# A change to a kernel

A Trainium2 kernel in Tile. Each change is traced through the code before it is run; then its result is given, and at the end why.

## The inputs

From the reference program:

~~~python
D_MODEL = 2048
BATCH = 1
SEQ = 512
DEPTH = 1
NSA_WIDTH = D_MODEL // 2
GLA_WIDTH = D_MODEL - NSA_WIDTH
MIX_WIDTH = NSA_WIDTH + GLA_WIDTH
NSA_HEAD_DIM = 64
NSA_HEADS = NSA_WIDTH // NSA_HEAD_DIM
NSA_KV_HEADS = 4
NSA_Q_PER_KV = NSA_HEADS // NSA_KV_HEADS
CMP_BLOCK = 32
CMP_STRIDE = 16
SEL_BLOCK = 64
N_SEL = 16
WINDOW = 512
N_BRANCH = 3
GLA_HEADS = 4
GLA_DV = GLA_WIDTH // GLA_HEADS
GLA_DK = GLA_DV // 2
GLA_GATE_RANK = 16
GLA_GATE_NORM = 16.0
GLA_CHUNK = 64
N_GROUPS = 4
EXPERTS_PER_GROUP = 8
N_EXPERTS = N_GROUPS * EXPERTS_PER_GROUP
TOP_K = 2
EXPERT_FF = D_MODEL // 4
MOE_BLOCK = 128
EPS = 1e-6
NEG = -1e30
FORCE = 1e30
IN_SPLITS = (NSA_HEADS * NSA_HEAD_DIM,
             2 * N_BRANCH * NSA_KV_HEADS * NSA_HEAD_DIM,
             N_BRANCH * NSA_HEADS,
             GLA_HEADS * GLA_DK,
             GLA_HEADS * GLA_DK,
             GLA_HEADS * GLA_DV,
             GLA_HEADS * GLA_DV,
             GLA_GATE_RANK)
~~~

The reference program's inputs, by name, type and shape:

~~~text
x: float32 [1, 512, 2048]
c: float32 [1, 2048]
w_ada: float32 [1, 2048, 12288]
b_ada: float32 [1, 12288]
norm1_w: float32 [1, 2048]
w_in: float32 [1, 2048, 5696]
cmp_pos_k: float32 [1, 32, 64]
cmp_w1_k: float32 [1, 2048, 64]
cmp_w2_k: float32 [1, 64, 64]
cmp_pos_v: float32 [1, 32, 64]
cmp_w1_v: float32 [1, 2048, 64]
cmp_w2_v: float32 [1, 64, 64]
gla_w_gate2: float32 [1, 16, 512]
gla_b_gate: float32 [1, 512]
gla_norm_w: float32 [1, 256]
w_out: float32 [1, 2048, 2048]
norm2_w: float32 [1, 2048]
w_router_group: float32 [1, 2048, 4]
b_router_group: float32 [1, 4]
w_router_expert: float32 [1, 2048, 32]
b_router_expert: float32 [1, 32]
w_expert_gate: float32 [1, 32, 2048, 512]
w_expert_up: float32 [1, 32, 2048, 512]
w_expert_down: float32 [1, 32, 512, 2048]
norm_f_w: float32 [2048]
~~~

## The kernel

This version passes the check below. Parts that the changes do not touch are left out, as marked.

~~~python
from contextlib import ExitStack
import concourse.bass as bass
import concourse.tile as tile
from concourse import mybir
from concourse.bass import ds
from concourse._compat import with_exitstack
F32 = mybir.dt.float32
F32R = mybir.dt.float32r
BF = mybir.dt.bfloat16
I32 = mybir.dt.int32
U8 = mybir.dt.uint8
AF = mybir.ActivationFunctionType
OP = mybir.AluOpType
AX = mybir.AxisListType
PSUM = bass.MemoryType.PSUM
DRAM = bass.MemoryType.DRAM
S = 512
D = 2048
NT = S // 128
KT = D // 128
EPS = 1e-6
FAR = -1e33
BIG = 3e38
NE = 32
FF = 512
CAPS = (32, 64)
NSMALL = 16
WARM = 6
O_Q, O_KC, O_VC, O_KS, O_VS, O_KW, O_VW = 0, 1024, 1280, 1536, 1792, 2048, 2304
O_GATE, O_GQ, O_GK, O_GV, O_OG, O_LR = 2560, 2608, 3120, 3632, 4656, 5680
@with_exitstack
def block_kernel(ctx, tc, a, out, dbg=None, stop=None):
    nc = tc.nc
    dbg = dbg or {}
    def dump(name, ap):
        if name in dbg:
            nc.sync.dma_start(dbg[name], ap)
# ... lines 38 to 41 left out
    consts = ctx.enter_context(tc.tile_pool(name="consts", bufs=1))
    big = ctx.enter_context(tc.tile_pool(name="big", bufs=1))
    ring = ctx.enter_context(tc.tile_pool(name="ring", bufs=4))
    dram = ctx.enter_context(tc.tile_pool(name="dram", bufs=1, space=DRAM))
    def raw_tile(shape):
        return ring.tile(shape, F32, name="raw")
    ident = consts.tile([128, 128], F32, name="ident")
    ones = consts.tile([128, 128], F32, name="ones")
    mhalf = consts.tile([128, 8], F32, name="mhalf")
    colv = consts.tile([128, 70], F32, name="colv")
    bada = consts.tile([128, 96], F32, name="bada")
    modc = consts.tile([128, 6, KT], F32, name="modc")
    csil = consts.tile([128, KT], F32, name="csil")
    s1 = consts.tile([128, KT], F32, name="s1")
    w2c = consts.tile([128, KT], F32, name="w2c")
    colp = consts.tile([128, 4, 12], F32, name="colp")
    modp = consts.tile([128, 2, 4, 4], F32, name="modp")
    w2p = consts.tile([128, 4, 4], F32, name="w2p")
# ... lines 60 to 62 left out
    nc.gpsimd.affine_select(ident, ident, pattern=[[1, 128]], compare_op=OP.not_equal,
                            fill=1.0, base=0, channel_multiplier=-1)
    def rsqrt_small(dst, src, shape, mul):
        p, f = shape
        nc.vector.tensor_scalar(dst, src, mul, EPS, op0=OP.mult, op1=OP.add)
        nc.gpsimd.tensor_tensor(dst, dst, mhalf[:p, :f], OP.pow)
    def two_parts(name, shape):
        return [[big.tile([128, *shape], F32R, name=f"{name}{w}{n}", tag=f"{w}{n}") for n in range(4)]
                for w in ("hi", "lo")]
    hthi, htlo = two_parts("ht", (4, S))
    P1 = ExitStack()
    psA = P1.enter_context(tc.tile_pool(name="psA", bufs=1, space=PSUM))
    def pj():
        return psA.tile([128, 512], F32, name="pj", bufs=2)
    def sc():
        return psA.tile([128, 512], F32, name="sc", bufs=3)
    def pt():
        return psA.tile([128, 512], F32, name="pt", bufs=2)
    def pv():
        return psA.tile([128, 512], F32, name="pv", bufs=1)
    wsp = P1.enter_context(tc.tile_pool(name="wsp", bufs=4))
    PA = ExitStack()
    accp = PA.enter_context(tc.tile_pool(name="accp", bufs=5))
    st = ExitStack()
    stp = st.enter_context(tc.tile_pool(name="stp", bufs=1))
    xnT = stp.tile([128, KT, S], F32, name="xnT")
    vrow = stp.tile([70, 128], F32, name="vrow")
    brow = stp.tile([96, 128], F32, name="brow")
# ... lines 91 to 97 left out
    prow4 = stp.tile([12, 512], F32, name="prow4")
    nc.scalar.dma_start(prow4[0:8], a["b_ada"][0, 3 * D:5 * D].rearrange("(a b) -> a b", b=512))
    nc.scalar.dma_start(prow4[8:12], a["norm2_w"][0].rearrange("(a b) -> a b", b=512))
    ps = pt()
    nc.tensor.transpose(ps[:, 0:70], vrow, ident[:70, :70])
    nc.vector.tensor_copy(colv, ps[:, 0:70])
    ps = pt()
    nc.tensor.transpose(ps[:, 0:96], brow, ident[:96, :96])
    nc.vector.tensor_copy(bada, ps[:, 0:96])
    ps = pt()
# ... lines 108 to 111 left out
    def ada_macs(q, k0, nk, ps=None):
        w = 128 * nk
        nr = 16 // nk
        acc = accp.tile([128, 512], F32, name="acc")[:, 0:w]
        c0 = q * D + 128 * k0
# ... lines 117 to 134 left out
    def ada_sums(q, accs):
        ps = pt()
        for c in range(4):
            nc.tensor.matmul(ps[32 * c:32 * c + 32], ones[:, 0:32], accs[c], start=True, stop=True)
        row = accp.tile([128, 512], F32, name="acc")
# ... lines 140 to 153 left out
    def ada_two(k0, nk):
        cols = slice(k0, k0 + nk)
        for q in (1, 0):
# ... lines 157 to 159 left out
            row = accp.tile([128, 512], F32, name="acc")[:, 0:128 * nk]
# ... lines 161 to 168 left out
    def ada_steps(q):
        accs = []
        for cc in range(4):
            accs.append((yield from ada_macs(q, 4 * cc, 4)))
        ada_sums(q, accs)
        if q == 4:
            nc.vector.scalar_tensor_tensor(w2c, modc[:, 4, :], 1.0, colv[:, 32:48], op0=OP.add, op1=OP.mult)
            nc.vector.scalar_tensor_tensor(w2p.rearrange("p n j -> p j n"), modp[:, 1].rearrange("p n j -> p j n"), 1.0,
                                           colp[:, :, 8:12], op0=OP.add, op1=OP.mult)
    def run(gen):
        while True:
            try:
                next(gen)
            except StopIteration as e:
                return e.value
    ss1 = stp.tile([128, NT], F32, name="ss1")
    r1 = stp.tile([128, NT], F32, name="r1")
    xts = []
    for i in range(NT):
        xt = raw_tile([128, D])
        nc.sync.dma_start(xt, x[i * 128:(i + 1) * 128, :])
        xts.append(xt)
    for i in range(NT):
        sq = stp.tile([128, D], F32, name="sq")
        nc.scalar.activation(sq, xts[i], AF.Square, accum_out=ss1[:, i:i + 1])
        rsqrt_small(r1[:, i:i + 1], ss1[:, i:i + 1], (128, 1), 1.0 / D)
        dg = stp.tile([128, 128], F32, name="dg", bufs=2)
# ... lines 196 to 204 left out
    def proj_load(parts):
        raw = raw_tile([128, KT, 128])
        n = 0
        for c0, m in parts:
            nc.sync.dma_start(raw[:, :, n:n + m], w_in[:, c0:c0 + m].rearrange("(k p) c -> p k c", p=128))
            n += m
        return raw
    first = [pj(), pj(), sc(), sc(), sc(), pv()]
    chunks = [(0, 4), (4, 4), (8, 4), (12, 4)]
    run(ada_two(*chunks[0]))
    for ci, (k0, nk) in enumerate(chunks):
        k1 = k0 + nk
        steps = 2 * chunks[ci + 1][1] if k1 < KT else 0
        nxt = ada_two(*chunks[ci + 1]) if steps else iter(())
        nc.vector.scalar_tensor_tensor(s1[:, k0:k1], modc[:, 1, k0:k1], 1.0, colv[:, 16 + k0:16 + k1],
                                       op0=OP.add, op1=OP.mult)
        rkv = stp.tile([128, 4, 512], F32, name="rkv", bufs=2)
        nc.sync.dma_start(rkv[:, 0:nk], w_in[128 * k0:128 * k1, O_KC:O_KC + 512].rearrange("(k p) c -> p k c", p=128))
        rks = stp.tile([128, 4, 256], F32, name="rks", bufs=2)
        for b0, c0 in ((0, O_KS), (128, O_VS)):
# ... lines 225 to 231 left out
        for bi in range(6):
            src = rkv[:, 0:nk, 128 * bi:128 * bi + 128] if bi < 4 else \
                rks[:, 0:nk, 128 * (bi - 4):128 * (bi - 4) + 128]
            hi = wsp.tile([128, 4, 128], F32R, name="whi")
            lo = wsp.tile([128, 4, 128], F32R, name="wlo")
# ... lines 237 to 245 left out
        for _ in nxt:
# ... lines 247 to 257 left out
    def ada_some(n):
        ada_owed[0] += n
        while ada_owed[0] >= 1:
            ada_owed[0] -= 1
            next(ada_rest, None)
    PW = ExitStack()
    wk = PW.enter_context(tc.tile_pool(name="wk", bufs=1))
    def proj(parts, raw=None):
        raw = raw or proj_load(parts)
        n = sum(m for _, m in parts)
        ps = pj()
        for p in range(4):
            hi = wsp.tile([128, 4, 128], F32R, name="whi")
            lo = wsp.tile([128, 4, 128], F32R, name="wlo")
# ... lines 272 to 281 left out
    mixd = dram.tile([KT, 128, S], F32, name="mixd")
    base = wk.tile([128, 512], F32, name="base")
# ... lines 284 to 287 left out
    cdist = wk.tile([128, NT, 32], F32, name="cdist")
# ... lines 289 to 294 left out
    rowok = wk.tile([128, 1], F32, name="rowok")
# ... lines 296 to 298 left out
    kcbd = [wk.tile([128, 64], F32, name=f"kcbd{g}") for g in range(4)]
    vcbd = [wk.tile([128, 128], F32, name=f"vcbd{g}") for g in range(4)]
# ... lines 301 to 303 left out
    def compress_shift(banks):
        a2s = []
        for pair in range(2):
            ps = banks[pair]
            for hf in range(2):
                a2 = wk.tile([128, 528], F32, name="a2", tag="s", bufs=4)
# ... lines 310 to 317 left out
    def compress_in(a2s, w1, w2, pos):
        w1t = []
        for hh in range(2):
            t = wk.tile([128, 8, 64], F32, name="cw1", tag="PT", bufs=4)
            nc.scalar.dma_start(t, w1[1024 * hh:1024 * hh + 1024].rearrange("(j p) c -> p j c", p=128))
            w1t.append(t)
        w2t = wk.tile([64, 64], F32, name="cw2", tag="cw2", bufs=2)
        nc.scalar.dma_start(w2t, w2)
        prow = wk.tile([16, 128], F32, name="cpr", tag="cpr")
        nc.scalar.dma_start(prow, pos.rearrange("(j two) d -> j (two d)", two=2))
        ps = pt()
        nc.tensor.transpose(ps[:, 0:16], prow, ident[:16, :16])
        pcol = wk.tile([128, 16], F32, name="cpc", tag="cpc", bufs=2)
        nc.vector.tensor_copy(pcol, ps[:, 0:16])
        blk = raw_tile([128, 16, 4, 32])
# ... lines 333 to 341 left out
    def compress(which, blk, w1t, w2t):
        ps = pt()
        for j in range(16):
            nc.tensor.matmul(ps[0:64, 0:128], w1t[j // 8][:, j % 8], blk[:, j], start=(j == 0), stop=(j == 15))
        u = wk.tile([64, 128], F32, name="cu", tag="pc", bufs=2)
        t = wk.tile([64, 128], F32, name="ct", tag="pc", bufs=2)
# ... lines 348 to 351 left out
        nc.scalar.activation(t, t, AF.Tanh, scale=0.7978845608028654)
        nc.vector.tensor_scalar(t, t, 1.0, 0.5, op0=OP.add, op1=OP.mult)
        nc.vector.tensor_mul(u, u, t)
        ps = pt()
# ... lines 356 to 373 left out
    glr = wk.tile([128, 512], F32, name="glr")
    nc.gpsimd.memset(glr, 0.0)
    sg = wk.tile([128, NT, 48], F32, name="sg")
    wg2 = wk.tile([128, 512], F32, name="wg2")
# ... lines 378 to 380 left out
    ps = pt()
# ... lines 382 to 386 left out
    ptc = wk.tile([128, 512], F32, name="ptc")
    nc.gpsimd.memset(ptc, 0.0)
    def k_split(ps):
        his, los = [], []
        for hf in range(2):
            h = slice(64 * hf, 64 * hf + 64)
            o = slice(64 - 64 * hf, 128 - 64 * hf)
            hi = wk.tile([128, 512], F32R, name="khi", tag="k", bufs=8)
            lo = wk.tile([128, 512], F32R, name="klo", tag="k", bufs=8)
# ... lines 396 to 402 left out
    def v_tok(ps):
        vt = wk.tile([128, 512], F32, name="vt", tag="vt", bufs=1)
        nc.scalar.copy(vt, ps)
        p2 = pt()
        for i in range(NT):
            nc.tensor.transpose(p2[:, i * 128:(i + 1) * 128], vt[:, i * 128:(i + 1) * 128], ident)
        v = wk.tile([128, NT, 128], F32, name="v", tag="v", bufs=4)
        nc.scalar.copy(v, p2.rearrange("p (i c) -> p i c", i=NT))
        return v
# ... lines 412 to 424 left out
    for pair in range(2):
        if pair:
            K = [k_split(proj([(o + 128, 128)])) for o in (O_KS, O_KW)]
            V = [v_tok(proj([(o + 128, 128)])) for o in (O_VS, O_VW)]
        else:
            K, V = [KS0, KW0], [VS0, VW0]
        for j in range(4 * pair, 4 * pair + 4):
# ... lines 432 to 434 left out
            qn = wk.tile([128, 512], F32, name="qn", tag="qn", bufs=1)
            nc.scalar.activation(qn, ps, AF.Copy, scale=0.125)
            qh = [wk.tile([128, 512], F32R, name=f"q2{r}", tag="q2", bufs=6) for r in range(2)]
            ql = wk.tile([128, 512], F32R, name="ql", tag="s", bufs=4)
# ... lines 439 to 444 left out
            for r in range(2):
                s_ = wk.tile([128, 512], F32, name="strip", tag="strip", bufs=2)
                nc.vector.tensor_scalar(s_, base, slope[2 * j + r], None, op0=OP.mult)
                strips.append(s_)
            cst = wk.tile([128, NT, 2, 32], F32, name="cst", tag="cst", bufs=1)
# ... lines 450 to 455 left out
            pc = wk.tile([128, 8, 32], F32, name="pc", tag="pc", bufs=2)
            sm = wk.tile([128, 16], F32, name="csm", tag="csm", bufs=2)
# ... lines 458 to 476 left out
            for i in range(NT):
                W = 128 * (i + 1)
                WN = max(W, 256)
                for br in range(2):
                    mx = wk.tile([128, 8], F32, name="mx", tag="mx", bufs=4)
                    ss = []
                    for r in range(2):
# ... lines 484 to 488 left out
                        s_ = wk.tile([128, 512], F32, name="s", tag="s", bufs=4)
# ... lines 490 to 502 left out
                    for r in range(2):
# ... lines 504 to 511 left out
                        p_ = wk.tile([128, 512], F32, name="PT", tag="PT", bufs=4)
# ... lines 513 to 521 left out
            mo = wk.tile([128, 512], F32, name="mo", tag="s", bufs=4)
# ... lines 523 to 530 left out
    jm = wk.tile([128, 32], F32, name="jm")
    im = wk.tile([128, 32], F32, name="im")
    pcol = wk.tile([128, 1], I32, name="pcol")
    irow = wk.tile([128, 32], I32, name="irow")
# ... lines 535 to 537 left out
    jrow = wk.tile([128, 32], I32, name="jrow")
    xrow = wk.tile([128, 32], I32, name="xrow")
    nc.vector.tensor_tensor(jrow, pcol.to_broadcast([128, 32]), irow, OP.bitwise_xor)
    masks = {}
    for m in (16, 8, 4, 2, 1, 0):
        mk = wk.tile([128, 32], F32, name=f"mk{m}")
# ... lines 544 to 554 left out
        mu = wk.tile([128, 32], U8, name=f"mu{m}")
        nc.vector.tensor_copy(mu, mk)
        masks[m] = mu
    def gt(name, tag="k", bufs=8, shape=(128, 512)):
        return wk.tile(list(shape), F32, name=name, tag=tag, bufs=bufs)
    def mix_load(q):
        nk = 4 if q < 3 else 2
        mr = raw_tile([128, 4, S])
        nc.sync.dma_start(mr[:, 0:nk], mixd[4 * q:4 * q + nk].rearrange("k p t -> p k t"))
        return q, mr, nk
    def wo_load(n, q):
        wt = raw_tile([128, 4, 512])
        nc.sync.dma_start(wt, w_out[512 * q:512 * q + 512, 512 * n:512 * n + 512].rearrange("(k p) c -> p k c", p=128))
        return wt
    for h in range(4):
        ps = pt()
# ... lines 571 to 573 left out
        nc.scalar.activation(z, ps, AF.Identity, bias=colv[:, 66 + h:67 + h])
        nc.scalar.activation(e, z, AF.Abs)
        nc.scalar.activation(e, e, AF.Exp, scale=-1.0)
        nc.scalar.activation(e, e, AF.Ln, bias=1.0)
# ... lines 578 to 584 left out
        ps = proj([(O_GQ + 128 * h, 128)])
        gq = gt("gq", "q2", 6)
        nc.scalar.activation(gq, ps, AF.Copy, scale=128.0 ** -0.5)
        ps = proj([(O_GK + 128 * h, 128)])
        gk = gt("gk", "q2", 6)
        nc.scalar.copy(gk, ps)
        AT = gt("at", "PT", 4, (128, NT, 128))
# ... lines 592 to 640 left out
        nc.scalar.activation(eb, b, AF.Exp, scale=0.0625)
# ... lines 642 to 647 left out
        nc.scalar.activation(kx, kx, AF.Exp, scale=-0.0625)
        nc.vector.tensor_mul(kx, kx, gk)
        ps = pt()
# ... lines 651 to 655 left out
        for hf in range(2):
            ps = proj([(O_GV + 256 * h + 128 * hf, 128)])
            vt = wk.tile([128, 512], F32, name="gvt", tag="vt", bufs=1)
# ... lines 659 to 701 left out
        on = []
# ... lines 703 to 718 left out
        for hf in range(2):
            mo = wk.tile([128, 512], F32, name="mo", tag="s", bufs=4)
# ... lines 721 to 727 left out
    for _ in ada_rest:
# ... lines 729 to 734 left out
    RS = ExitStack()
    x1p = RS.enter_context(tc.tile_pool(name="x1p", bufs=1, side="right"))
    mp = RS.enter_context(tc.tile_pool(name="mp", bufs=1, side="right"))
    x1 = x1p.tile([128, NT, D], F32, name="x1")
    def mix_split(q, mr, nk):
        for k in range(nk):
            kt = 4 * q + k
            nc.scalar.copy(mhi[kt // 4][:, kt % 4], mr[:, k])
            (nc.gpsimd if k == 3 else nc.vector).tensor_tensor(mlo[kt // 4][:, kt % 4], mr[:, k], mhi[kt // 4][:, kt % 4].bitcast(F32),
                                                               OP.subtract)
    def row_chunk(col, n, pool, tag, bufs, psum):
        ps = psum()
        for j in range(4):
            nc.tensor.transpose(ps[:, 128 * j:128 * j + 128],
                                col[:, 4 * n + j:4 * n + j + 1].to_broadcast([128, 128]), ident)
        r = pool.tile([128, 512], F32, name=tag, tag=tag, bufs=bufs)
        nc.scalar.copy(r, ps)
        return r
    lgc = consts.tile([128, 36], F32, name="lgc")
    wr2 = mp.tile([128, KT, 36], F32, name="wr2")
    def sm(name, shape, dt=F32, tag=None):
        return mp.tile(list(shape), dt, name=name, tag=tag or name)
    def wo_products(kt, i, hl):
        ts = slice(128 * i, 128 * i + 128)
        nc.tensor.matmul(pso[i], mhi[kt // 4][:, kt % 4, ts], hl[0], start=(kt == 0), stop=False)
        nc.tensor.matmul(pso[i], mhi[kt // 4][:, kt % 4, ts], hl[1], start=False, stop=False)
        nc.tensor.matmul(pso[i], mlo[kt // 4][:, kt % 4, ts], hl[0], start=False, stop=(kt == KT - 1))
    ada_rest = ada_steps(5)
    ssp = sm("ssp", (128, NT, 4))
    r2 = sm("r2", (128, NT))
# ... lines 765 to 767 left out
    for n in range(4):
        cs = slice(512 * n, 512 * n + 512)
# ... lines 770 to 774 left out
        for q in range(4):
# ... lines 776 to 786 left out
            for k in range(4):
                hi = wsp.tile([128, 512], F32R, name="ohi", tag="whi")
                lo = wsp.tile([128, 512], F32R, name="olo", tag="wlo")
# ... lines 790 to 810 left out
        for i in range(NT):
# ... lines 812 to 815 left out
            jk = mp.tile([128, 512], F32, name="jk", tag="xe", bufs=3)
            nc.scalar.activation(jk, x1[:, i, cs], AF.Square, accum_out=ssp[:, i, n:n + 1])
            if n == 3:
# ... lines 819 to 821 left out
                for j in range(4):
                    c = 512 * n + 128 * j
                    nc.tensor.transpose(ps[:, 128 * j:128 * j + 128], x1[:, i, c:c + 128], ident)
                zT = mp.tile([128, 512], F32, name="zT", tag="xe", bufs=3)
                zc = nc.scalar.copy(zT, ps)
                for j in range(4):
                    nc.tensor.matmul(plg[0:36, 128 * i:128 * i + 128], wr2[:, 12 + j], zT[:, 128 * j:128 * j + 128],
                                     start=False, stop=(j == 3), skip_group_check=True)
                lgT = mp.tile([36, 128], F32, name="lgT", tag="lgT", bufs=2)
                nc.vector.tensor_copy(lgT, plg[0:36, 128 * i:128 * i + 128])
# ... lines 832 to 836 left out
        for j in range(4 if n < 3 else 0):
# ... lines 838 to 841 left out
            zT = mp.tile([128, 512], F32, name="zT", tag="xe", bufs=3)
            nc.scalar.copy(zT, ps)
            nc.tensor.matmul(plg[0:36], wr2[:, 4 * n + j], zT, start=(n == 0 and j == 0), stop=False,
                             skip_group_check=True)
    dump("x1", x1)
    dump("modc2", modc)
    h2h, h2l = [None] * 4, [None] * 4
    def h2_chunk(n):
        cs = slice(512 * n, 512 * n + 512)
        h2h[n] = big.tile([128, NT, 512], F32R, name=f"h2h{n}", tag=f"hi{n}")
        h2l[n] = big.tile([128, NT, 512], F32R, name=f"h2l{n}", tag=f"lo{n}")
        for i in range(NT):
            src = x1[:, i, cs].rearrange("t (p j) -> t j p", j=4)
            hi = h2h[n][:, i].rearrange("t (j p) -> t j p", j=4)
            lo = h2l[n][:, i].rearrange("t (j p) -> t j p", j=4)
            nc.scalar.activation(hi, src, AF.Copy, scale=r2[:, i:i + 1])
            nc.vector.scalar_tensor_tensor(lo, src, r2[:, i:i + 1], hi.bitcast(F32), op0=OP.mult, op1=OP.subtract)
    h2_chunk(0)
    with tc.issue_after(tr.ins):
        ps2 = sc()
        for _ in range(WARM):
# ... lines 863 to 869 left out
    iot = sm("iot", (128, 128))
    nc.gpsimd.iota(iot, pattern=[[1, 128]], base=1, channel_multiplier=0, allow_small_or_imprecise_dtypes=True)
    c8 = sm("c8", (128, 8))
    nc.gpsimd.iota(c8, pattern=[[-1, 8]], base=8, channel_multiplier=0, allow_small_or_imprecise_dtypes=True)
    def first_max(dst, src, n, m, tmp):
        nc.vector.tensor_reduce(m, src, axis=AX.X, op=OP.max)
        nc.vector.tensor_tensor(dst, src, m[:, :, None].to_broadcast([128, n, 8]), OP.is_equal)
        nc.vector.tensor_tensor(dst, dst, c8[:, None, :].to_broadcast([128, n, 8]), OP.mult)
        nc.vector.tensor_reduce(tmp, dst, axis=AX.X, op=OP.max)
        nc.vector.tensor_tensor(dst, dst, tmp[:, :, None].to_broadcast([128, n, 8]), OP.is_equal)
    def onehot(places, cols):
        G = mp.tile([128, NT, 128], F32R, name="G", tag="G", bufs=2)
        for c0, cn, s0, sn in cols:
            ins = nc.vector.tensor_tensor(G[:, :, s0:s0 + cn * sn].rearrange("p i (e s) -> p i e s", e=cn),
                                          iot[:, None, None, 0:sn].to_broadcast([128, NT, cn, sn]),
                                          places[:, :, c0:c0 + cn, None].to_broadcast([128, NT, cn, sn]), OP.is_equal)
        return G, ins
    o1 = sm("o1", (128, NT, 40))
# ... lines 888 to 905 left out
    ps = pt()
# ... lines 907 to 914 left out
    pos1 = sm("pos1", (128, NT, NE))
# ... lines 916 to 919 left out
    nc.vector.tensor_copy(cntc, ps[0:NE, 160:161])
    dump("pos1", pos1)
    G0, g_ins = onehot(pos1, [(0, 2, 0, 64)])
    t4 = sm("t4", (128, NT, 4))
# ... lines 924 to 939 left out
    W_ = sm("W_", (128, NT, NE))
# ... lines 941 to 951 left out
    LM = ExitStack()
    lm = LM.enter_context(tc.tile_pool(name="lm", bufs=1))
    psB = LM.enter_context(tc.tile_pool(name="psB", bufs=2, space=PSUM))
    def pB(tag):
        return psB.tile([128, 512], F32, name=tag, tag=tag)
    g2b = []
    def gate_rows():
        for n in range(4):
            ps = pB("pst")
            for j in range(4):
                nc.tensor.transpose(ps[:, 128 * j:128 * j + 128],
                                    modc[:, 5, 4 * n + j:4 * n + j + 1].to_broadcast([128, 128]), ident)
            r = lm.tile([128, 512], F32, name=f"g2b{n}")
            nc.scalar.copy(r, ps)
            g2b.append(r)
    count = [0]
    def wtile():
        count[0] += 1
        early = {8: ("yz",) * 4, 9: ("yz", "T", "aT", "sg")}.get(count[0])
        if early:
            return [mp.tile([128, 512], F32, name="we", tag=t, bufs=5 if t == "yz" else 1) for t in early]
        if (count[0] - 2 * (count[0] > 9)) % 7 in (2, 4, 6):
            t = lm.tile([128, 4, 512], F32, name="raw2", bufs=3)
        else:
            t = raw_tile([128, 4, 512])
        return t
    wg_, wu_, wd_ = a["w_expert_gate"][0], a["w_expert_up"][0], a["w_expert_down"][0]
    def one(w, e):
        return w[ds(e, 1) if not isinstance(e, int) else slice(e, e + 1)]
    def load_in(w, e, n):
        t = wtile()
        src = one(w, e)[:, 512 * n:512 * n + 512].rearrange("o (p k) c -> p (o k) c", k=4)
        if isinstance(t, list):
            for k in range(4):
                nc.sync.dma_start(t[k], src[:, k])
            return t
        nc.sync.dma_start(t, src)
        return [t[:, k] for k in range(4)]
    def load_down(e, kk, hf):
        t = wtile().rearrange("p (k c) f -> p k (c f)", k=2)
        nc.sync.dma_start(t, one(wd_, e)[:, 256 * kk:256 * kk + 256, 1024 * hf:1024 * hf + 1024].rearrange(
            "o (k p) c -> p (o k) c", p=128))
        return t
    class Block:
        def __init__(self, experts, G, GW, cuts=((0, 512),)):
            self.experts, self.G, self.GW, self.cuts = experts, G, GW, cuts
            self.unit = min(sn for _, _, sn in experts)
            self.parts = [(x, s0 + u) for x, (_, s0, sn) in enumerate(experts) for u in range(0, sn, self.unit)]
            self.xe, self.xt, self.y = {}, {}, {}
        def gather(self, n, i):
            if i == 0:
                self.pg = pB("pst")
            nc.tensor.matmul(self.pg, self.G[:, i], h2h[n][:, i], start=(i == 0), stop=False)
            ins = nc.tensor.matmul(self.pg, self.G[:, i], h2l[n][:, i], start=False, stop=(i == NT - 1))
            if i == NT - 1:
                self.xe[n] = mp.tile([128, 512], F32, name="xe", tag="xe", bufs=3)
                nc.scalar.copy(self.xe[n], self.pg)
            return ins
        def turn(self, n):
            ps = pB("pst")
            xe = self.xe.pop(n)
            for j in range(4):
                ins = nc.tensor.transpose(ps[:, 128 * j:128 * j + 128], xe[:, 128 * j:128 * j + 128], ident)
            xt = self.xt[n] = mp.tile([128, 4, 128], F32, name="xt", tag="xT", bufs=3)
            for j in range(4):
                nc.scalar.activation(xt[:, j], ps[:, 128 * j:128 * j + 128], AF.Identity, scale=w2p[:, n, j:j + 1],
                                     bias=modp[:, 0, n, j:j + 1])
            return ins
        def gate_up(self, n, which):
            if n == 0 and which == 0:
                self.gu = pB("pgu"), pB("pgu")
            wts = [load_in((wg_, wu_)[which], e, n) for e, _, _ in self.experts]
            u = self.unit
            for k in range(4):
                for x, s0 in self.parts:
                    ins = nc.tensor.matmul(self.gu[which][s0:s0 + u], self.xt[n][:, k, s0:s0 + u], wts[x][k],
                                           start=(n == 0 and k == 0), stop=(n == 3 and k == 3))
            if n == 3 and which:
                self.sg = mp.tile([128, 512], F32, name="sg_", tag="sg", bufs=1)
                nc.scalar.activation(self.sg, self.gu[0], AF.Silu)
                nc.vector.tensor_mul(self.sg, self.sg, self.gu[1])
            return ins
        def weights(self):
            ps = pB("pst")
            for i in range(NT):
                ins = nc.tensor.transpose(ps[:, 128 * i:128 * i + 128], self.GW[:, i], ident)
            self.T = mp.tile([128, 512], F32R, name="T", tag="T", bufs=1)
            nc.vector.tensor_scalar(self.T, ps, 0.0, None, op0=OP.is_gt)
            jk = mp.tile([128, 512], F32, name="jk2", tag="xe", bufs=3)
            self.ws = mp.tile([128, 1], F32, name="ws", tag="ws", bufs=2)
            nc.scalar.activation(jk, ps, AF.Copy, accum_out=self.ws)
            return ins
        def turn_up(self):
            ps = pB("pst")
            for j in range(4):
                ins = nc.tensor.transpose(ps[:, 128 * j:128 * j + 128], self.sg[:, 128 * j:128 * j + 128], ident)
            self.aT = mp.tile([128, 4, 128], F32, name="aT", tag="aT", bufs=1)
            nc.scalar.copy(self.aT, ps.rearrange("p (j s) -> p j s", j=4))
            return ins
        def down(self, hf, kk):
# ... lines 1052 to 1055 left out
            for c in range(2):
# ... lines 1057 to 1061 left out
                if kk == 1:
                    n = 2 * hf + c
                    for c0, cn in self.cuts if n == 3 else ((0, 512),):
                        ys, yh, yl = (mp.tile([128, 512], dt, name="y", tag="yz", bufs=5)[:, 0:cn] for dt in (F32, F32R, F32R))
# ... lines 1066 to 1071 left out
        def scatter(self, n, i):
            for c0, cn, yh, yl in self.y[n]:
                ps = pB("pss")[:, 0:cn]
                nc.tensor.matmul(ps, self.T[:, 128 * i:128 * i + 128], yh, start=True, stop=False)
                ins = nc.tensor.matmul(ps, self.T[:, 128 * i:128 * i + 128], yl, start=False, stop=True)
                nc.vector.tensor_add(x1[:, i, c0:c0 + cn], x1[:, i, c0:c0 + cn], ps)
            return ins
    at = [None]
    def then(step, *args):
        if at[0] is None:
            at[0] = step(*args)
        else:
            with tc.issue_after(at[0].ins):
                at[0] = step(*args)
    def run_block(blk, prev, begin_next):
        for n in range(4):
            then(blk.gate_up, n, 0)
            if n < 3:
                before_gather(blk, n + 1)
                left = prev is not None and n < 2
                for i in range(NT):
                    then(blk.gather, n + 1, i)
                    if left and i in (0, 2):
                        then(prev.scatter, 2 + n, i // 2)
                if left:
                    then(prev.scatter, 2 + n, 2)
                    then(prev.scatter, 2 + n, 3)
                elif n == 2:
                    then(blk.weights)
                then(blk.turn, n + 1)
            then(blk.gate_up, n, 1)
        nxt = begin_next()
        if not g2b:
            gate_rows()
        if nxt is not None:
            for i in range(NT):
                then(nxt.gather, 0, i)
        then(blk.turn_up)
        if nxt is not None:
            then(nxt.turn, 0)
        then(blk.down, 0, 0)
        then(blk.down, 0, 1)
        then(blk.down, 1, 0)
        for i in range(NT):
            then(blk.scatter, 0, i)
        then(blk.down, 1, 1)
        for i in range(NT):
            then(blk.scatter, 1, i)
        return nxt
    poss = sm("poss", (128, NT, NE))
    Ws = sm("Ws", (128, NT, NE))
# ... lines 1123 to 1136 left out
    def sort_experts():
        nc.vector.scalar_tensor_tensor(key, cnt[0:NE], float(NE), erow[0:NE], op0=OP.mult, op1=OP.add)
        nc.vector.tensor_scalar(key[:, 0:2], key[:, 0:2], 1e6, None, op0=OP.add)
        nc.vector.scalar_tensor_tensor(keyc, cntc, float(NE), ecol, op0=OP.mult, op1=OP.add)
        nc.vector.tensor_scalar(keyc[0:2], keyc[0:2], 1e6, None, op0=OP.add)
        nc.vector.tensor_scalar(perm, key, keyc, 0.0, op0=OP.is_lt, op1=OP.add, accum_out=rank)
        nc.vector.tensor_scalar(perm, erow[0:NE], rank, None, op0=OP.is_equal)
        ps = pB("pss")
        nc.tensor.matmul(ps[:, 0:NE], ecol.to_broadcast([NE, 128]), perm, start=True, stop=True)
        nc.tensor.matmul(ps[:, NE:2 * NE], cntc.to_broadcast([NE, 128]), perm, start=True, stop=True)
        nc.vector.tensor_copy(ords, ps[:, 0:NE])
        nc.vector.tensor_copy(ordi, ords[0:1])
        nc.vector.tensor_copy(cnts, ps[:, NE:2 * NE])
        for src, dst in ((pos1, poss), (W_, Ws)):
            ps = pB("pss")
            for i in range(NT):
                nc.tensor.transpose(ps[0:NE, 128 * i:128 * i + 128], src[:, i], ident)
            tT = mp.tile([NE, 512], F32, name="tT", tag="xe", bufs=3)
            nc.scalar.copy(tT, ps[0:NE])
            ps = pB("pss")
            for i in range(NT):
                nc.tensor.matmul(ps[:, NE * i:NE * i + NE], tT[:, 128 * i:128 * i + 128], perm, start=True, stop=True)
            nc.vector.tensor_copy(dst, ps[:, 0:NT * NE].rearrange("p (i e) -> p i e", i=NT))
    def before_gather(blk, n):
        if blk is first:
            with tc.issue_after(g_ins.ins), tc.issue_after(zc.ins):
                h2_chunk(n)
                if n == 3:
                    sort_experts()
    def weighted(G, weights, cols):
        GW = mp.tile([128, NT, 128], F32, name="GW", tag="xe", bufs=3)
        for c0, cn, s0, sn in cols:
            nc.gpsimd.tensor_tensor(GW[:, :, s0:s0 + cn * sn].rearrange("p i (e s) -> p i e s", e=cn),
                                    G[:, :, s0:s0 + cn * sn].bitcast(F32).rearrange("p i (e s) -> p i e s", e=cn),
                                    weights[:, :, c0:c0 + cn, None].to_broadcast([128, NT, cn, sn]), OP.mult)
        return GW
    first = Block([(0, 0, 64), (1, 64, 64)], G0, weighted(G0, W_, [(0, 2, 0, 64)]))
    blocks = [[(NSMALL + b, 1, 0, 64), (2 * b, 2, 64, 32)] for b in range(8)]
    for q in range(3):
        blocks.insert(2 + 3 * q, [(NSMALL + 8 + 2 * q, 2, 0, 64)])
    def begin_next():
        if not blocks:
            return None
        cols = blocks.pop(0)
        G, _ = onehot(poss, cols)
        experts = [(nc.values_load(ordi[0:1, c:c + 1], engines=[mybir.EngineType.SP], min_val=0, max_val=NE - 1),
                    s0 + sn * (c - c0), sn) for c0, cn, s0, sn in cols for c in range(c0, c0 + cn)]
        return Block(experts, G, weighted(G, Ws, cols), ((0, 512),) if blocks else ((0, 256), (256, 256)))
    blk, prev = first, None
    for i in range(NT):
        then(blk.gather, 0, i)
    then(blk.turn, 0)
    while blk is not None:
        prev, blk = blk, run_block(blk, prev, begin_next)
    for n in (2, 3):
        for i in range(NT):
# ... lines 1193 to 1213 left out
    sl4 = sm("sl4", (128, NT))
    we4 = sm("we4", (128, NT))
    tov = sm("tov", (128, NT, NE), tag="om")
    def squares(n):
        for i in range(NT):
            jk = mp.tile([128, 512], F32, name="jk3", tag="xe", bufs=3)
            nc.scalar.activation(jk, x1[:, i, 512 * n:512 * n + 512], AF.Square, accum_out=ssp[:, i, n:n + 1])
# ... lines 1221 to 1223 left out
    with tc.For_i(0, n_reg, 1):
# ... lines 1225 to 1228 left out
        e_reg = nc.values_load(ei[0:1, 0:1], engines=[mybir.EngineType.SP], min_val=0, max_val=NE - 1)
# ... lines 1230 to 1235 left out
        nc.vector.tensor_reduce(sl4, tov, axis=AX.X, op=OP.add)
        nc.vector.tensor_scalar(sl4, sl4, bse, None, op0=OP.subtract)
        nc.vector.tensor_tensor(tov, Ws, selb, OP.mult)
        nc.vector.tensor_reduce(we4, tov, axis=AX.X, op=OP.add)
        G = mp.tile([128, NT, 128], F32R, name="G", tag="G", bufs=2)
        GW = mp.tile([128, NT, 128], F32, name="GW", tag="xe", bufs=3)
        for i in range(NT):
            nc.vector.tensor_scalar(G[:, i], iot, sl4[:, i:i + 1], None, op0=OP.is_equal)
            nc.vector.tensor_scalar(GW[:, i], G[:, i].bitcast(F32), we4[:, i:i + 1], None, op0=OP.mult)
        blk = Block([(e_reg, 0, 128)], G, GW)
        for n in range(4):
            for i in range(NT):
                blk.gather(n, i)
            blk.turn(n)
# ... lines 1250 to 1262 left out
    ssf = sm("ssf", (128, NT))
    nc.vector.tensor_reduce(ssf, ssp, axis=AX.X, op=OP.add)
    rsqrt_small(ssf, ssf, (128, NT), 1.0 / D)
    nfb = []
    for n in range(4):
        ps = pB(("pst", "pd")[n % 2])
# ... lines 1269 to 1271 left out
        r = mp.tile([128, 512], F32, name="nfb", tag="xT", bufs=3)
# ... lines 1273 to 1275 left out
    for hf in range(2):
        for i in range(NT):
            for n in (2 * hf, 2 * hf + 1):
                cs = slice(512 * n, 512 * n + 512)
                nc.vector.scalar_tensor_tensor(o[i][:, cs], x1[:, i, cs], ssf[:, i:i + 1], nfb[n],
                                               op0=OP.mult, op1=OP.mult)
                nc.sync.dma_start(out[0, 128 * i:128 * i + 128, cs], o[i][:, cs])
    LM.close()
    RS.close()
_INS = ['x', 'c', 'w_ada', 'b_ada', 'norm1_w', 'w_in', 'cmp_pos_k', 'cmp_w1_k', 'cmp_w2_k', 'cmp_pos_v',
# ... lines 1286 to 1288 left out
def kernel(**inputs):
# ... lines 1290 to 1294 left out
    for name in _INS:
        arr = _np.ascontiguousarray(inputs[name])
        arrays[f"in_{name}_dram"] = arr
        args[name] = nc.dram_tensor(f"in_{name}_dram", arr.shape, mybir.dt.from_np(arr.dtype),
                                    kind="ExternalInput").ap()
    out = nc.dram_tensor("out_0_dram", (1, S, D), F32, kind="ExternalOutput").ap()
# ... lines 1301 to 1305 left out
~~~

## The check

Each version is built for the chip and then run in the instruction-level simulator with its race detector on. The run must end, and the outputs must be finite and agree with the reference within bounds. A version can fail by a data race, a semaphore race, a deadlock, NaN or inf, wrong values, a read of memory that it has not written, or a refusal by the build. The simulator fills memory that was never written with NaN and refuses most reads of bytes that still belong to an earlier tile. Tile gives a tile its slot at its first write; tiles of one tag take their slots in the order in which the code first writes them, while other ready work may be reordered; a deadlock over slots is found when the kernel is built.

## Change 1, to the kernel above

~~~diff
--- before.py
+++ after.py
@@ -751,7 +751,7 @@
         nc.scalar.copy(r, ps)
         return r
     lgc = consts.tile([128, 36], F32, name="lgc")
-    wr2 = mp.tile([128, KT, 36], F32, name="wr2")
+    wr2 = mp.tile([128, KT, 36], F32, name="wr2", tag="G", bufs=1)
     def sm(name, shape, dt=F32, tag=None):
         return mp.tile(list(shape), dt, name=name, tag=tag or name)
     def wo_products(kt, i, hl):
@@ -823,7 +823,7 @@
                     c = 512 * n + 128 * j
                     nc.tensor.transpose(ps[:, 128 * j:128 * j + 128], x1[:, i, c:c + 128], ident)
                 zT = mp.tile([128, 512], F32, name="zT", tag="xe", bufs=3)
-                zc = nc.scalar.copy(zT, ps)
+                nc.scalar.copy(zT, ps)
                 for j in range(4):
                     nc.tensor.matmul(plg[0:36, 128 * i:128 * i + 128], wr2[:, 12 + j], zT[:, 128 * j:128 * j + 128],
                                      start=False, stop=(j == 3), skip_group_check=True)
@@ -845,18 +845,6 @@
                              skip_group_check=True)
     dump("x1", x1)
     dump("modc2", modc)
-    h2h, h2l = [None] * 4, [None] * 4
-    def h2_chunk(n):
-        cs = slice(512 * n, 512 * n + 512)
-        h2h[n] = big.tile([128, NT, 512], F32R, name=f"h2h{n}", tag=f"hi{n}")
-        h2l[n] = big.tile([128, NT, 512], F32R, name=f"h2l{n}", tag=f"lo{n}")
-        for i in range(NT):
-            src = x1[:, i, cs].rearrange("t (p j) -> t j p", j=4)
-            hi = h2h[n][:, i].rearrange("t (j p) -> t j p", j=4)
-            lo = h2l[n][:, i].rearrange("t (j p) -> t j p", j=4)
-            nc.scalar.activation(hi, src, AF.Copy, scale=r2[:, i:i + 1])
-            nc.vector.scalar_tensor_tensor(lo, src, r2[:, i:i + 1], hi.bitcast(F32), op0=OP.mult, op1=OP.subtract)
-    h2_chunk(0)
     with tc.issue_after(tr.ins):
         ps2 = sc()
         for _ in range(WARM):
@@ -878,12 +866,14 @@
         nc.vector.tensor_reduce(tmp, dst, axis=AX.X, op=OP.max)
         nc.vector.tensor_tensor(dst, dst, tmp[:, :, None].to_broadcast([128, n, 8]), OP.is_equal)
     def onehot(places, cols):
-        G = mp.tile([128, NT, 128], F32R, name="G", tag="G", bufs=2)
+        G = mp.tile([128, NT, 128], F32, name="G", tag="G", bufs=1)
         for c0, cn, s0, sn in cols:
-            ins = nc.vector.tensor_tensor(G[:, :, s0:s0 + cn * sn].rearrange("p i (e s) -> p i e s", e=cn),
+            nc.vector.tensor_tensor(G[:, :, s0:s0 + cn * sn].rearrange("p i (e s) -> p i e s", e=cn),
                                           iot[:, None, None, 0:sn].to_broadcast([128, NT, cn, sn]),
                                           places[:, :, c0:c0 + cn, None].to_broadcast([128, NT, cn, sn]), OP.is_equal)
-        return G, ins
+        GR = mp.tile([128, NT, 128], F32, name="GR", tag="GR", bufs=2)
+        nc.vector.tensor_tensor(GR, G, r2[:, :, None].to_broadcast([128, NT, 128]), OP.mult)
+        return G, GR
     o1 = sm("o1", (128, NT, 40))
     m1 = sm("m1", (128, NT, 5))
     tm = sm("tm", (128, NT, 5))
@@ -919,7 +909,7 @@
     nc.vector.tensor_copy(cnt, ps[:, 128:160])
     nc.vector.tensor_copy(cntc, ps[0:NE, 160:161])
     dump("pos1", pos1)
-    G0, g_ins = onehot(pos1, [(0, 2, 0, 64)])
+    G0, GR0 = onehot(pos1, [(0, 2, 0, 64)])
     t4 = sm("t4", (128, NT, 4))
     w1 = sm("w1", (128, NT))
     w2 = sm("w2", (128, NT))
@@ -967,14 +957,16 @@
     count = [0]
     def wtile():
         count[0] += 1
-        early = {8: ("yz",) * 4, 9: ("yz", "T", "aT", "sg")}.get(count[0])
+        early = {12: ("yz",) * 4, 13: ("yz", "T", "aT", "sg")}.get(count[0])
         if early:
             return [mp.tile([128, 512], F32, name="we", tag=t, bufs=5 if t == "yz" else 1) for t in early]
-        if (count[0] - 2 * (count[0] > 9)) % 7 in (2, 4, 6):
-            t = lm.tile([128, 4, 512], F32, name="raw2", bufs=3)
-        else:
-            t = raw_tile([128, 4, 512])
-        return t
+        at = (count[0] - 2 * (count[0] > 13)) % 11
+        if at in (3, 6, 9):
+            return lm.tile([128, 4, 512], F32, name="raw2", bufs=3)
+        if at in (2, 5, 8, 0):
+            n = (2, 5, 8, 0).index(at)
+            return big.tile([128, 4, 512], F32, name="raw3", tag=f"lo{n}")
+        return raw_tile([128, 4, 512])
     wg_, wu_, wd_ = a["w_expert_gate"][0], a["w_expert_up"][0], a["w_expert_down"][0]
     def one(w, e):
         return w[ds(e, 1) if not isinstance(e, int) else slice(e, e + 1)]
@@ -992,30 +984,24 @@
         nc.sync.dma_start(t, one(wd_, e)[:, 256 * kk:256 * kk + 256, 1024 * hf:1024 * hf + 1024].rearrange(
             "o (k p) c -> p (o k) c", p=128))
         return t
+    acc = [big.tile([128, NT, 512], F32, name=f"acc{n}", tag=f"hi{n}") for n in range(4)]
     class Block:
-        def __init__(self, experts, G, GW, cuts=((0, 512),)):
-            self.experts, self.G, self.GW, self.cuts = experts, G, GW, cuts
+        def __init__(self, experts, GR, GW, src=None, cuts=((0, 512),)):
+            self.experts, self.GR, self.GW, self.cuts = experts, GR, GW, cuts
+            self.src = acc if src is None else src
             self.unit = min(sn for _, _, sn in experts)
             self.parts = [(x, s0 + u) for x, (_, s0, sn) in enumerate(experts) for u in range(0, sn, self.unit)]
-            self.xe, self.xt, self.y = {}, {}, {}
-        def gather(self, n, i):
-            if i == 0:
+            self.xt, self.y = {}, {}
+        def gather(self, n, j):
+            if j == 0:
                 self.pg = pB("pst")
-            nc.tensor.matmul(self.pg, self.G[:, i], h2h[n][:, i], start=(i == 0), stop=False)
-            ins = nc.tensor.matmul(self.pg, self.G[:, i], h2l[n][:, i], start=False, stop=(i == NT - 1))
-            if i == NT - 1:
-                self.xe[n] = mp.tile([128, 512], F32, name="xe", tag="xe", bufs=3)
-                nc.scalar.copy(self.xe[n], self.pg)
-            return ins
-        def turn(self, n):
-            ps = pB("pst")
-            xe = self.xe.pop(n)
-            for j in range(4):
-                ins = nc.tensor.transpose(ps[:, 128 * j:128 * j + 128], xe[:, 128 * j:128 * j + 128], ident)
-            xt = self.xt[n] = mp.tile([128, 4, 128], F32, name="xt", tag="xT", bufs=3)
-            for j in range(4):
-                nc.scalar.activation(xt[:, j], ps[:, 128 * j:128 * j + 128], AF.Identity, scale=w2p[:, n, j:j + 1],
-                                     bias=modp[:, 0, n, j:j + 1])
+                self.xt[n] = mp.tile([128, 4, 128], F32, name="xt", tag="xT", bufs=3)
+            ps = self.pg[:, 128 * j:128 * j + 128]
+            for i in range(NT):
+                ins = nc.tensor.matmul(ps, x1[:, i, 512 * n:512 * n + 512].rearrange("t (p j) -> t j p", j=4)[:, j],
+                                       self.GR[:, i], start=(i == 0), stop=(i == NT - 1))
+            nc.scalar.activation(self.xt[n][:, j], ps, AF.Identity, scale=w2p[:, n, j:j + 1],
+                                 bias=modp[:, 0, n, j:j + 1])
             return ins
         def gate_up(self, n, which):
             if n == 0 and which == 0:
@@ -1074,7 +1060,8 @@
                 ps = pB("pss")[:, 0:cn]
                 nc.tensor.matmul(ps, self.T[:, 128 * i:128 * i + 128], yh, start=True, stop=False)
                 ins = nc.tensor.matmul(ps, self.T[:, 128 * i:128 * i + 128], yl, start=False, stop=True)
-                nc.vector.tensor_add(x1[:, i, c0:c0 + cn], x1[:, i, c0:c0 + cn], ps)
+                nc.vector.tensor_add(acc[n][:, i, c0 - 512 * n:c0 - 512 * n + cn],
+                                     self.src[n][:, i, c0 - 512 * n:c0 - 512 * n + cn], ps)
             return ins
     at = [None]
     def then(step, *args):
@@ -1087,28 +1074,23 @@
         for n in range(4):
             then(blk.gate_up, n, 0)
             if n < 3:
-                before_gather(blk, n + 1)
+                if n == 2 and blk is first:
+                    sort_experts()
                 left = prev is not None and n < 2
-                for i in range(NT):
-                    then(blk.gather, n + 1, i)
-                    if left and i in (0, 2):
-                        then(prev.scatter, 2 + n, i // 2)
-                if left:
-                    then(prev.scatter, 2 + n, 2)
-                    then(prev.scatter, 2 + n, 3)
-                elif n == 2:
+                for j in range(4):
+                    then(blk.gather, n + 1, j)
+                    if left:
+                        then(prev.scatter, 2 + n, j)
+                if n == 2:
                     then(blk.weights)
-                then(blk.turn, n + 1)
             then(blk.gate_up, n, 1)
         nxt = begin_next()
         if not g2b:
             gate_rows()
         if nxt is not None:
-            for i in range(NT):
-                then(nxt.gather, 0, i)
+            for j in range(4):
+                then(nxt.gather, 0, j)
         then(blk.turn_up)
-        if nxt is not None:
-            then(nxt.turn, 0)
         then(blk.down, 0, 0)
         then(blk.down, 0, 1)
         then(blk.down, 1, 0)
@@ -1157,20 +1139,15 @@
             for i in range(NT):
                 nc.tensor.matmul(ps[:, NE * i:NE * i + NE], tT[:, 128 * i:128 * i + 128], perm, start=True, stop=True)
             nc.vector.tensor_copy(dst, ps[:, 0:NT * NE].rearrange("p (i e) -> p i e", i=NT))
-    def before_gather(blk, n):
-        if blk is first:
-            with tc.issue_after(g_ins.ins), tc.issue_after(zc.ins):
-                h2_chunk(n)
-                if n == 3:
-                    sort_experts()
     def weighted(G, weights, cols):
         GW = mp.tile([128, NT, 128], F32, name="GW", tag="xe", bufs=3)
         for c0, cn, s0, sn in cols:
             nc.gpsimd.tensor_tensor(GW[:, :, s0:s0 + cn * sn].rearrange("p i (e s) -> p i e s", e=cn),
-                                    G[:, :, s0:s0 + cn * sn].bitcast(F32).rearrange("p i (e s) -> p i e s", e=cn),
+                                    G[:, :, s0:s0 + cn * sn].rearrange("p i (e s) -> p i e s", e=cn),
                                     weights[:, :, c0:c0 + cn, None].to_broadcast([128, NT, cn, sn]), OP.mult)
         return GW
-    first = Block([(0, 0, 64), (1, 64, 64)], G0, weighted(G0, W_, [(0, 2, 0, 64)]))
+    first = Block([(0, 0, 64), (1, 64, 64)], GR0, weighted(G0, W_, [(0, 2, 0, 64)]),
+                  [x1[:, :, 512 * n:512 * n + 512] for n in range(4)])
     blocks = [[(NSMALL + b, 1, 0, 64), (2 * b, 2, 64, 32)] for b in range(8)]
     for q in range(3):
         blocks.insert(2 + 3 * q, [(NSMALL + 8 + 2 * q, 2, 0, 64)])
@@ -1178,14 +1155,13 @@
         if not blocks:
             return None
         cols = blocks.pop(0)
-        G, _ = onehot(poss, cols)
+        G, GR = onehot(poss, cols)
         experts = [(nc.values_load(ordi[0:1, c:c + 1], engines=[mybir.EngineType.SP], min_val=0, max_val=NE - 1),
                     s0 + sn * (c - c0), sn) for c0, cn, s0, sn in cols for c in range(c0, c0 + cn)]
-        return Block(experts, G, weighted(G, Ws, cols), ((0, 512),) if blocks else ((0, 256), (256, 256)))
+        return Block(experts, GR, weighted(G, Ws, cols), cuts=((0, 512),) if blocks else ((0, 256), (256, 256)))
     blk, prev = first, None
-    for i in range(NT):
-        then(blk.gather, 0, i)
-    then(blk.turn, 0)
+    for j in range(4):
+        then(blk.gather, 0, j)
     while blk is not None:
         prev, blk = blk, run_block(blk, prev, begin_next)
     for n in (2, 3):
@@ -1217,7 +1193,7 @@
     def squares(n):
         for i in range(NT):
             jk = mp.tile([128, 512], F32, name="jk3", tag="xe", bufs=3)
-            nc.scalar.activation(jk, x1[:, i, 512 * n:512 * n + 512], AF.Square, accum_out=ssp[:, i, n:n + 1])
+            nc.scalar.activation(jk, acc[n][:, i], AF.Square, accum_out=ssp[:, i, n:n + 1])
     for n in range(4):
         squares(n)
     n_reg = nc.values_load(nov[0:1, 0:1], min_val=0, max_val=40)
@@ -1237,16 +1213,15 @@
         nc.vector.tensor_scalar(sl4, sl4, bse, None, op0=OP.subtract)
         nc.vector.tensor_tensor(tov, Ws, selb, OP.mult)
         nc.vector.tensor_reduce(we4, tov, axis=AX.X, op=OP.add)
-        G = mp.tile([128, NT, 128], F32R, name="G", tag="G", bufs=2)
+        GR = mp.tile([128, NT, 128], F32, name="GR", tag="GR", bufs=2)
         GW = mp.tile([128, NT, 128], F32, name="GW", tag="xe", bufs=3)
         for i in range(NT):
-            nc.vector.tensor_scalar(G[:, i], iot, sl4[:, i:i + 1], None, op0=OP.is_equal)
-            nc.vector.tensor_scalar(GW[:, i], G[:, i].bitcast(F32), we4[:, i:i + 1], None, op0=OP.mult)
-        blk = Block([(e_reg, 0, 128)], G, GW)
+            nc.vector.tensor_scalar(GR[:, i], iot, sl4[:, i:i + 1], r2[:, i:i + 1], op0=OP.is_equal, op1=OP.mult)
+            nc.vector.tensor_scalar(GW[:, i], iot, sl4[:, i:i + 1], we4[:, i:i + 1], op0=OP.is_equal, op1=OP.mult)
+        blk = Block([(e_reg, 0, 128)], GR, GW)
         for n in range(4):
-            for i in range(NT):
-                blk.gather(n, i)
-            blk.turn(n)
+            for j in range(4):
+                blk.gather(n, j)
             for which in range(2):
                 blk.gate_up(n, which)
         blk.weights()
@@ -1277,7 +1252,7 @@
         for i in range(NT):
             for n in (2 * hf, 2 * hf + 1):
                 cs = slice(512 * n, 512 * n + 512)
-                nc.vector.scalar_tensor_tensor(o[i][:, cs], x1[:, i, cs], ssf[:, i:i + 1], nfb[n],
+                nc.vector.scalar_tensor_tensor(o[i][:, cs], acc[n][:, i], ssf[:, i:i + 1], nfb[n],
                                                op0=OP.mult, op1=OP.mult)
                 nc.sync.dma_start(out[0, 128 * i:128 * i + 128, cs], o[i][:, cs])
     LM.close()
~~~

### Trace

Step 1. Hunks in order.
- `wr2` joins tag "G" with `bufs=1` in `mp`; 16·36·4 = 2304 B.
- The name `zc` is dropped.
- `h2_chunk`, `h2h`, `h2l` and their use of tags hi/lo are removed.
- `onehot`: G becomes F32 with `bufs=1`; a new `GR` (tag "GR", 2 buffers) holds G times `r2`. The second return value changes.
- `G0, GR0` replaces `G0, g_ins`.
- `wtile`: the early counts move from 8, 9 to 12, 13; the cycle grows from 7 to 11; `raw3` uses `big` tags lo0 to lo3.
- `acc` takes `big` tags hi0 to hi3. `Block` takes GR and `src`; `gather(n, j)` writes xt directly; `turn` goes.
- `scatter` writes `acc` from `self.src`.
- `run_block`: new loops; `sort_experts` is called directly at n == 2.
- `before_gather` is removed; `weighted` loses its bitcast; `first` and `begin_next` pass GR.
- `squares`, the overflow loop and the output read `acc` or use GR.

Step 2. Tag "G" with one slot. The slot is the larger of 2304 and G's 4·128·4 = 2048 B. Does `wr2` have to outlive G0? Its printed reads are the `plg` matmuls, all coded before `G0, GR0 = onehot(...)`. G0 then waits for their release. Later G tiles are read only by the GR multiply and by `weighted`, both coded before the next `onehot`. The space in `mp` was 2304 + 2·2048 = 6400 B; now it is 2304 + 2·2048 (GR) = 6400 B. No growth.

Step 3. Removed `h2_chunk`. Its values were x1·r2 with columns permuted by `"t (p j) -> t j p"`. The new gather uses the same view of x1 as the stationary operand and GR = G·r2 as the moving one. The output partition is p and the column is slot s, for feature 512n + 4p + j. The old `turn` produced xt[p, j, s] from the same element, and scale `w2p[:, n, j]` and bias `modp[:, 0, n, j]` are unchanged. Both matmul operands are F32 in SBUF, 128×128, and the output goes to PSUM. The layout agrees.

Step 4. PSUM in `gather`. One bank `pg` takes four groups j at columns 128j. Can `start` for j = 1 spoil j = 0? The Trainium skill's PSUM page says `first_mm` clears bits over the bank, not data; group 0 has already ended with `stop=(i == NT - 1)`, and nothing adds to it later. ScalarE reads columns 0–127 while TensorE would write 128–255 of the same bank, but Tile serializes two engines on one bank of one tensor. The two "pst" slots suffice, since scatter uses "pss".

Step 5. x1 and `acc`. Could a block's scatter alter what a later gather reads? Scatter now writes only `acc[n]`; x1 stays as the residual. The first block has `src` = x1 slices, so `acc` is written for n = 0, 1 at its end and n = 2, 3 inside the second block, before any block reads those as source. The indices `c0 - 512 * n` run 0 to 512, or 0–256 and 256–512 with cuts. Each `acc[n][:, i]` is covered by the first block's cuts `(0, 512)`, assuming the left-out part of `down` stores offsets as before; that part is not guessed at.

Step 6. Names. In `wtile`, `at` is assigned, so it is local and does not disturb the outer `at = [None]`. `acc` inside `ada_macs` is also assigned locally. The keyword `cuts=` is used in `begin_next`. Nothing is lost here.

Step 7. `wtile` counts. Without early tiles, counts 1 to 11 give `at` = 1..10, 0: ring at 1, 4, 7, 10 (four slots), raw2 at 3, 6, 9 (three slots), raw3 at 2, 5, 8, 0 (lo0 to lo3). Eleven slots, each used once. The first block has two experts, so each `gate_up` makes two `load_in` calls:
- n = 0: counts 1, 2 for which = 0; 3, 4 for which = 1.
- n = 1: 5, 6; 7, 8.
- n = 2: 9, 10; 11, 12.
- n = 3: 13, 14; 15, 16.

Count 12 is expert 1 of `gate_up(2, 1)` and takes four "yz" slots of five. Count 13 is expert 0 of `gate_up(3, 0)` and takes `("yz", "T", "aT", "sg")`. "yz" is then full with five tiles, all read by gate_up before `down` first writes a y.

Step 8. Is tag "T" still free at count 13? `run_block` at n = 2 does `gate_up(2, 0)` (counts 9, 10), the gathers, then `if n == 2: then(blk.weights)`, then `gate_up(2, 1)` (11, 12). Only at n = 3 does count 13 come. `weights` writes `self.T = mp.tile([128, 512], F32R, name="T", tag="T", bufs=1)` by `nc.vector.tensor_scalar(self.T, ps, 0.0, ...)`. So the block's own T is written, in code order, before the "we" tile of tag "T". In the version before, count 9 was expert 0 of `gate_up(2, 0)`, coded ahead of `weights`; the order was the other way round.

Step 9. When is the block's T released? Its readers are the `scatter` matmuls, `self.T[:, 128 * i:128 * i + 128]`, for n = 0, 1 after `down`, and for n = 2, 3 in the next block. These need yh and yl from `down`, which needs `aT` from `turn_up`, which needs `self.sg`. `self.sg` is written by Silu of `self.gu[0]` when `n == 3 and which`, after `gate_up(3, 0)`.

Step 10. What does `gate_up(3, 0)` need? For expert 0, `wts[0][1]` is the list's second element, the tile in tag "T", filled by `nc.sync.dma_start(t[k], src[:, k])` with k = 1. That DMA must have the sole "T" slot, which the block's T holds. The cycle: DMA k = 1 → release of T → scatter → down → turn_up → sg → `gate_up(3, 0)` → DMA k = 1. These are data dependences, not merely priorities, so no reordering breaks the cycle. Tiles of one tag take slots in code order, so the DMA cannot overtake `weights` either.

Step 11. Could the count start above zero? `count = [0]` precedes `wtile`, and the first printed caller is `gate_up` of `first`. The old pair 8, 9 followed seven buffers and the new pair 12, 13 follows eleven, which fits a start at 1. Three loads before the first `gate_up` would be required to move count 13 ahead of `weights`; no printed line shows any.

Step 12. "aT" and "sg" at count 13: their block tiles are first written in `turn_up` and `gate_up(3, 1)`, both after count 13, so those two close well. Only "T" is reversed.

Step 13. The overflow loop: `tensor_scalar` with two [128, 1] F32 scalars writes GR and GW; both scalars share a dtype. `blk.src` defaults to `acc`. No separate fault appears.

Step 14. Weighing. The arithmetic, banks and space hold up. The single-slot tag "T" gives a cycle that exists on every schedule and is met while the build allots slots, before any value is simulated. The forecast is a deadlock over slots, between the early weight tile of count 13 and the first block's T.

Verdict before the run: it deadlocks (chance of passing: 4 in 100).

### Result

The version deadlocked.

~~~text
DeadlockException: Deadlock detected!
Tile we_9924 (needed by I-9928, InstDMACopy from kernel.py::978) is waiting for a slot of tag 'T' of pool 'mp' (bufs=1); all of that tag's slots are held by T_9900.
Tile G_10952 (needed by I-10953, InstTensorTensor from kernel.py::871) is waiting for a slot of tag 'G' (without tag= or offset=, a tile's tag is its name) of pool 'mp' (bufs=1); all of that tag's slots are held by G_10448.
Tile raw_10161 (needed by I-10162, InstDMACopy from kernel.py::980) is waiting for a slot of tag 'raw' (without tag= or offset=, a tile's tag is its name) of pool 'ring' (bufs=4); all of that tag's slots are held by raw_10053, raw_10067, raw_10119, raw_9931.
If the tiles on a line above must be live at the same time, raise bufs= for their tag or give some of them another tag.
  line 1276, in kernel: with tile.TileContext(nc) as tc:
~~~

## Trying a fix

Step 10 found this cycle: we_9924 is count 13's second piece, and T_9900 is the first block's T. The G_10952 and raw_10161 lines are likely work stalled behind it. The repair must order blk.weights after gate_up(3, 0), keeping the early buffers without more space.

~~~diff
--- before.py
+++ after.py
@@ -1082,6 +1082,6 @@
                     if left:
                         then(prev.scatter, 2 + n, j)
-                if n == 2:
-                    then(blk.weights)
+            else:
+                then(blk.weights)
             then(blk.gate_up, n, 1)
         nxt = begin_next()
~~~

The early T tile is now written and read by gate_up(3, 0) before weights writes the block's T; down and both scatters still follow. Space is unchanged, and the xe order stays GW, two tT, jk2, next GW. The G and raw waits should clear with T. The remaining risk is hidden code, chiefly where the output tiles o take slots beside acc, or wrong values that the deadlock concealed. Chance of passing: 80 in 100.

The patched version passed the check.

The run confirms that moving `blk.weights` behind `gate_up(3, 0)` cures the slot cycle: the borrowed "T" tile is now written and read first. The "G" and "raw" waits went too, as expected. The placement applies to later blocks as well, which borrow no "T" tile; it gives up `weights` ahead of `gate_up(2, 1)`, and no part of the change. The try's "must" is too strict: borrowing loads numbered so that they are coded ahead of `weights` would not meet this cycle either. The forecast's worry over hidden code did not come true. The patched version was not run on a chip.

## Why change 1 failed

The rule that decides is in the check's text: tiles of one tag are first written in code order, so in a single-slot tag a borrowing tile coded after the tag's own tile must wait for that tile's release. It closes a cycle when the release itself needs the borrowed data. Before change 1, count 9 was expert 0 of `gate_up(2, 0)`, coded ahead of `weights`, and that order protected these lines.

On a chip. The build stops while the instructions are being ordered, so no program exists and nothing reaches a chip.

The trace in hindsight. Steps 7 to 10 decided it, and their count holds: loads 9 and 10 belong to `gate_up(2, 0)`, 11 and 12 to `gate_up(2, 1)`, 13 and 14 to `gate_up(3, 0)`. The message settles step 11's doubt about the starting count, since the borrowed tile is met after `T_9900`. Step 5 rests on left-out offsets in `down`, and step 9's link through `down` is only partly printed. Steps 2 to 6, on layout, banks and names, are not contradicted: the patched version passed with those lines as changed.

To carry over. When a change renumbers which load borrows a single-buffer tag, count the loads per call and check that the borrowing tile is first written before the tag's own tile, whose release depends on that load.
